# A change to a kernel

A Trainium2 kernel in raw Bass. Each change is traced through the code before it is run; then its result is given, and at the end why.

## The inputs

From the reference program:

~~~python
D_MODEL = 1024
BATCH = 1
SEQ = 256
DEPTH = 2
CHUNK = 64
N_META = 16
SB_HEADS = 8
SB_HEAD_DIM = 64
SB_WIDTH = SB_HEADS * SB_HEAD_DIM
CONV_CH = D_MODEL // 2
CONV_K = 31
D_FF = 2816
Q_BLOCK = 128
NORM_EPS = 1e-6
LN_EPS = 1e-5
IN_SIZES = [SB_WIDTH, SB_WIDTH, SB_WIDTH, CONV_CH, CONV_CH, D_MODEL, D_MODEL]
IN_SPLITS = [int(s) for s in np.cumsum(IN_SIZES)[:-1]]
IN_WIDTH = int(sum(IN_SIZES))
N_MIXERS = 4
RMS_EPS = 1e-6
D_FF_2 = ((8 * D_MODEL // 3 + 255) // 256) * 256
DA_HEAD_DIM = 64
DA_HEADS = D_MODEL // (2 * DA_HEAD_DIM)
DA_QBLOCK = 128
RT_HEADS = 4
RT_KEY_DIM = D_MODEL // RT_HEADS
RT_VAL_DIM = 2 * RT_KEY_DIM
RT_CHUNK = 128
SG_WIDTH = 3 * D_MODEL
SG_GROUPS = 8
SG_CHUNK = 128
LRU_WIDTH = ((4 * D_MODEL // 3 + 255) // 256) * 256
LRU_BLOCK = 128
LRU_BLOCKS = LRU_WIDTH // LRU_BLOCK
CONV_WIDTH = 4
RG_C = 8.0
_drawn_inputs = setup_inputs
def setup_inputs(seed=0):
    out = dict(first_inputs(seed))
    for name, value in second_inputs(seed + 1).items():
        if name != "x":
            out[name + "_2"] = value
    return out
def setup_inputs(seed=0):
    import zlib
    import numpy as np
    out = dict(_drawn_inputs(seed))
    spreads = {}
    factors = {'ffn1_norm_2': 3.791,
     'ffn2_norm_2': 5.923,
     'da_q_gain_2': 4.668,
     'da_k_gain_2': 5.247,
     'da_subln_2': 10.688,
     'rt_subln_2': 58.0}
    for name, (base, spread) in spreads.items():
        noise = np.random.default_rng([zlib.crc32(name.encode()), seed]).standard_normal(out[name].shape)
        drawn = base * np.exp(spread * noise) if base else spread * noise
        out[name] = __import__('jax').numpy.asarray(drawn.astype(out[name].dtype))
    for name, factor in factors.items():
        out[name] = (out[name] * factor).astype(out[name].dtype)
    return out
~~~

## The kernel

This version passes the check below. Parts that the changes do not touch are left out, as marked.

~~~python
import math
from contextlib import ExitStack
import numpy as np
import concourse.bass as bass
from concourse import mybir
D = 1024
KD = D // 128
META = 16
SEQ = 256
T = META + SEQ
FF = 2816
FT = FF // 128
HALF = FT // 2
K8 = KD * 128
K11 = HALF * 128
RING = 4
CONV_K = 31
CH = 4
SB_HEADS = 8
DA_HEADS = 8
RT_HEADS = 4
LAM_INIT = 0.8 - 0.6 * math.exp(0.0)
RMS_EPS = 1e-6
LN_EPS = 1e-5
PHASES = ["ffn", "mix", "ffn", "ffn", "mix", "ffn", "final", "ffn", "da", "ffn", "ffn", "rt", "ffn"]
FINAL = PHASES.index("final")
LAST_MIX = FINAL - 2
STREAM = {
# ... lines 29 to 34 left out
ACCS = {"ffn": 2 * FT, "mix": 36 + 16, "da": 24, "rt": 48, "final": 0}
# ... lines 36 to 38 left out
        out.append(dict(P=p, P8=p8, P11=p11, A=a, F=f))
# ... lines 40 to 49 left out
COLS = [c for kind in PHASES for count, c in STREAM[kind] for _ in range(count)]
LN_EXP, SILU = "natural_log_exp_and_others", "silu_and_others"
def first_col(y):
    return 0 if y <= LAST_MIX else META
def u_base(y):
    return KD * (y if y <= FINAL else y - 1)
S_TILES = [(0, 0, T), (128, T, T - 128), (256, T + T - 128, T - 256)]
SW = S_TILES[2][1] + S_TILES[2][2]
PLACE = [*range(12, 20), *range(4, 12), *range(0, 4), *range(28, 36), *range(20, 28)]
A_SLOT, B_SLOT, V_SLOT, Q_SLOT, K_SLOT, G_SLOT = 12, 16, 0, 4, 8, 20
CPAD = CONV_K - 1
DVE_CONV, DVE_TAPS, DVE_HEAD_TAPS = (0, 1), 2, 3
POOL_CONV, POOL_TAPS, POOL_HEAD_TAPS = (2, 3), 3, 2
FOUR_BANKS = 8 * (RT_HEADS + 1)
TAP_RING = 4
GATES_AT = [1] * 10 + [1, 0, 1, 0, 1, 0, 1, 1, 1, 0]
def gate_panels(half):
    n = sum(GATES_AT[:half])
    return range(20 + n, 20 + n + GATES_AT[half]) if half < len(GATES_AT) else range(0)
def build(nc, w8, w11, xT, small, cst, lam, outT):
    f32 = mybir.dt.float32
    f32r = mybir.dt.float32r
    ALU = mybir.AluOpType
    ACT = mybir.ActivationFunctionType
    AX = mybir.AxisListType
    ctx = ExitStack()
    with ctx:
        def sb(name, shape, dt=f32, where=None):
            return (where or ctx).enter_context(nc.sbuf_tensor(name, shape, dt))
        def sem(name):
            return ctx.enter_context(nc.semaphore(name))
        raw = sb("raw", [128, RING, K11])
        whi = sb("whi", [128, RING, K11], f32r)
        wlo = sb("wlo", [128, RING, K11], f32r)
# ... lines 84 to 88 left out
        R = sb("R", [128, T])
# ... lines 90 to 100 left out
        lam2 = sb("lam2", [128, 5])
        C0 = 2 * CH * (CONV_K + 3)
        def conv_w(l, c, k):
            return sgain[:, (l * CH + c) * (CONV_K + 3) + k:(l * CH + c) * (CONV_K + 3) + k + 1]
        q_raw, k_gain, sub_raw = (sgain[:, C0 + j:C0 + j + 1] for j in range(3))
        q_gain, sub_gain = lam2[:, 3:4], lam2[:, 4:5]
        def rt_gain(j):
            return sgain[:, C0 + 3 + j:C0 + 4 + j]
        with ExitStack() as area:
            hid_hi = sb("hid_hi", [128, FT, T], f32r, area)
            hid_lo = sb("hid_lo", [128, FT, T], f32r, area)
            gt = sb("gt", [128, 2, T], f32, area)
            up = sb("up", [128, 2, T], f32, area)
            sl = sb("sl", [128, 2, T], f32, area)
            pr = sb("pr", [128, 2, T], f32, area)
            R2 = sb("R2", [128, T], f32, area)
            sq2 = sb("sq2", [128, T], f32, area)
        with ExitStack() as area:
            proj = sb("proj", [128, 36, T], f32, area)
            cpad = sb("cpad", [128, CH, CPAD + T], f32, area)
            qk = sb("qk", [128, 16, T], f32r, area)
# ... lines 122 to 159 left out
        with ExitStack() as area:
# ... lines 161 to 168 left out
            rat = sb("rat", [128, 384], f32, area)
            rat_hi = sb("rat_hi", [128, 384], f32r, area)
            rat_lo = sb("rat_lo", [128, 384], f32r, area)
            ro = sb("ro", [128, 16, SEQ], f32, area)
            rosq = sb("rosq", [128, 4, SEQ], f32, area)
            rro = sb("rro", [128, SEQ], f32, area)
            rg = sb("rg", [128, 2, SEQ], f32, area)
            rsg = sb("rsg", [128, 2, SEQ], f32, area)
            rp = sb("rp", [128, 2, SEQ], f32, area)
            ry_hi = sb("ry_hi", [128, 16, SEQ], f32r, area)
            ry_lo = sb("ry_lo", [128, 16, SEQ], f32r, area)
        bank = [ctx.enter_context(nc.psum_tensor(f"bank{i}", [128, 512], f32)) for i in range(8)]
        NORM = bank[7]
        raw_loaded = [sem(f"raw_loaded{i}") for i in range(RING)]
        hi_ready, lo_ready, panel_used = sem("hi_ready"), sem("lo_ready"), sem("panel_used")
        a_evac = sem("a_evac")
        h_done, u_hi_ready, u_ready = sem("h_done"), sem("u_hi_ready"), sem("u_ready")
        sq_done, ssq_done = sem("sq_done"), sem("ssq_done")
        norm_full, log_done, R_ready, eps_set = (sem(s) for s in ("norm_full", "log_done", "R_ready", "eps_set"))
        gains_joined, R_joined = sem("gains_joined"), sem("R_joined")
        silu_done, prod_done = sem("silu_done"), sem("prod_done")
        hid_hi_ready, hid_ready = sem("hid_hi_ready"), sem("hid_ready")
        gain_loaded, const_loaded, const_r = (sem(s) for s in ("gain_loaded", "const_loaded", "const_r"))
        x_loaded = [sem(f"x_loaded{i}") for i in range(2)]
        lam_step, lam_exp, table_loaded, stored = (sem(s) for s in ("lam_step", "lam_exp", "table_loaded", "stored"))
        pad_done, b_gate, cin_done, tap_done, tap_product, pool_tap_done = (
            sem(s) for s in ("pad_done", "b_gate", "cin_done", "tap_done", "tap_product", "pool_tap_done"))
# ... lines 196 to 198 left out
        m_hi_ready, m_ready, gate_done = (sem(s) for s in ("m_hi_ready", "m_ready", "gate_done"))
# ... lines 200 to 225 left out
        r_silu, r_p_done, r_y_hi, r_y_ready = (sem(s) for s in ("r_silu", "r_p_done", "r_y_hi", "r_y_ready"))
        block = ctx.enter_context(nc.Block())
        def win(y):
            return slice(first_col(y), T)
        def width(y):
            return T - first_col(y)
        def products(pe, out, slot, k, x_hi, x_lo, first, last):
            w_h, w_l = whi[:, slot, k * 128:k * 128 + 128], wlo[:, slot, k * 128:k * 128 + 128]
            pe.matmul(out, w_h, x_hi, start=first, stop=False)
            pe.matmul(out, w_h, x_lo, start=False, stop=False)
            return pe.matmul(out, w_l, x_hi, start=False, stop=last)
        def act_split(act, n, it=0):
            if not isinstance(it, int) or n < PANELS:
                act.wait_ge(raw_loaded[n % RING], 16 * (n // RING + 1) + 16 * it)
                if n >= RING:
                    act.wait_ge(panel_used, n - RING + 1 + RING * it)
                act.activation(whi[:, n % RING, 0:COLS[n]], raw[:, n % RING, 0:COLS[n]],
                               ACT.Copy).then_inc(hi_ready, 1)
        def dve_split(dve, n, it=0):
            if not isinstance(it, int) or n < PANELS:
                dve.wait_ge(hi_ready, n + 1 + RING * it)
                dve.tensor_tensor(wlo[:, n % RING, 0:COLS[n]], raw[:, n % RING, 0:COLS[n]],
                                  whi[:, n % RING, 0:COLS[n]], ALU.subtract).then_inc(lo_ready, 1)
        def norm_gain(y, f):
            return both_gains[:, f:f + 1] if y == FINAL else gain[:, y, f:f + 1]
        def act_update(act, y, f):
            if y == FINAL + 1 or y == len(PHASES):
                return
            if y == FINAL and f == 0:
                act.wait_ge(gains_joined, 1)
            act.wait_ge(h_done, KD * y + f + 1)
            act.activation(u_hi[:, f, win(y)], h[:, f, win(y)], ACT.Copy,
                           scale=norm_gain(y, f)).then_inc(u_hi_ready, 1)
        def dve_update(dve, y, f):
            if y == FINAL + 1 or y == len(PHASES):
                return
            dve.wait_ge(u_hi_ready, u_base(y) + f + 1)
            dve.scalar_tensor_tensor(out=u_lo[:, f, win(y)], in0=h[:, f, win(y)],
                                     scalar=norm_gain(y, f), in1=u_hi[:, f, win(y)],
                                     op0=ALU.mult, op1=ALU.subtract).then_inc(u_ready, 1)
        def pool_update(pool, y):
            if y == FINAL + 1:
                for f in range(1, KD):
                    pool.wait_ge(sq_done, (KD - 1) * y + f)
                    pool.wait_ge(ssq_done, KD * y + f)
                    pool.tensor_tensor(ssq[:, win(y)], ssq[:, win(y)], (sq, sq2)[f % 2][:, win(y)],
                                       ALU.add).then_inc(ssq_done, 1)
                return
            for f in range(KD):
                pool.wait_ge(h_done, KD * y + f + 1)
                if f == 0:
                    if y > 0:
# ... lines 278 to 280 left out
                else:
# ... lines 282 to 285 left out
                    pool.tensor_tensor(ssq[:, win(y)], ssq[:, win(y)], sq[:, win(y)],
                                       ALU.add).then_inc(ssq_done, 1)
        def norm_step(t):
            return 0 if t <= RT_HEADS else 1
        def panel_bank(j):
            return j % (2 if j < FOUR_BANKS else 4)
        def pe_norm(pe, y):
            if y == 0:
                pe.wait_ge(gain_loaded, 32)
            pe.wait_ge(ssq_done, KD * (y + 1))
            pe.matmul(NORM[:, 0:width(y)], mean_d, ssq[:, win(y)],
                      start=True, stop=True).then_inc(norm_full, 1)
        def act_norm(act, y):
            act.preload_act_table_set(LN_EXP)
            act.wait_ge(norm_full, y + 1)
            act_rsqrt(act, (R2 if y == FINAL + 1 else R)[:, win(y)], NORM[:, 0:width(y)], rms_eps, log_done, y + 1, R_ready)
        def act_rsqrt(act, out, src, eps, log_done, count, done):
            act.activation(out, src, ACT.Ln, bias=eps).then_inc(log_done, 1)
            act.wait_ge(log_done, count)
            act.activation(out, out, ACT.Exp, scale=-0.5).then_inc(done, 1)
        def pool_tap(i):
            return POOL_CONV[i % len(POOL_CONV)], i // len(POOL_CONV)
        @block.sync
        def _(sp):
            def load_x(i):
                half = KD // 2
                sp.dma_start(proj[:, half * i:half * i + half, :],
                             xT[D // 2 * i:D // 2 * (i + 1), :].rearrange("(f p) t -> p f t", p=128))\
                  .then_inc(x_loaded[i], 16)
            load_x(0)
            load_x(1)
            def panels(n0, count, src, d0, cols):
                def group(it, empty=False):
                    for j in range(RING):
                        n = n0 + j
                        if not empty:
                            sp.wait_ge(lo_ready, n - RING + 1 + RING * it)
                        sp.dma_start(raw[:, n % RING, 0:cols], src[d0 + j + RING * it, :, :])\
                          .then_inc(raw_loaded[n % RING], 16)
# ... lines 325 to 339 left out
            for f in range(KD):
                sp.wait_ge(h_done, KD * len(PHASES) + f + 1)
                sp.dma_start(outT[f * 128:f * 128 + 128, :], h[:, f, META:T]).then_inc(stored, 16)
            sp.wait_ge(stored, 16 * KD)
        @block.tensor
        def _(pe):
            def ffn(y):
                b, N, W = BASE[y], width(y), win(y)
                slow = y == 0
                def gate_up(it, norm=False):
                    for j in range(RING):
                        n, g = b["P"] + j, b["A"] + j
                        pe.wait_ge(lo_ready, n + 1 + RING * it)
                        if g + RING * it >= RING if isinstance(it, int) else True:
                            pe.wait_ge(a_evac, g - 3 + RING * it)
                        for k in range(KD):
                            if norm and j == 0 and slow:
                                pe.wait_ge(u_ready, u_base(y) + k + 1)
                            elif norm and j == 0 and k in (0, KD - 2, KD - 1):
                                pe.wait_ge(u_ready, u_base(y) + (KD - 2 if k == 0 else k + 1))
                            mm = products(pe, bank[g % 4][:, 0:N], n % RING, k, u_hi[:, k, W],
                                          u_lo[:, k, W], k == 0, k == KD - 1)
                        mm.then_inc(panel_used, 1)
                        if norm and y == FINAL + 1 and j == 0:
                            pe_norm(pe, FINAL)
                        if norm and j == (3 if y == FINAL + 1 else 1 if slow else 0):
                            if y == FINAL + 1:
                                pe.wait_ge(R_ready, y)
                            pe_norm(pe, y)
                gate_up(0, norm=True)
                with pe.Fori(1, 2 * FT // RING) as it:
                    gate_up(it)
                out_proj(y, b["P"] + 2 * FT, 2, HALF, lambda k: (hid_hi[:, k, W], hid_lo[:, k, W]),
                         hid_ready, b["F"] + FT, N)
            def out_proj(y, n0, per_tile, tiles, x, ready, count, N, lag=3):
                group = RING // per_tile
                with pe.Fori(0, KD // group) as it:
                    for j in range(group):
                        pe.wait_ge(h_done, KD * (y + 1) + j - 1 + group * it)
                        for q in range(per_tile):
                            n = n0 + per_tile * j + q
                            pe.wait_ge(lo_ready, n + 1 + RING * it)
                            for k in range(tiles):
                                K, last = q * tiles + k, per_tile * tiles - 1
                                if j == 0 and (K == 0 or K > last - lag):
                                    pe.wait_ge(ready, count - (lag if K == 0 else last - K))
                                mm = products(pe, bank[4 + j % 2][:, 0:N], n % RING, k, *x(K),
                                              K == 0, K == last)
                            mm.then_inc(panel_used, 1)
            def mix(y, l):
                b = BASE[y]
                P, A = b["P"], b["A"]
                W2, N2 = win(y + 1), width(y + 1)
                flat = qk[:, :, :].rearrange("p a t -> p (a t)")
                def in_panel(j, it=0, cols=T):
                    pe.wait_ge(lo_ready, P + j + 1 + RING * it)
                    pe.wait_ge(a_evac, A + j - 3 + RING * it)
                    for k in range(KD):
                        if j == 0 and isinstance(it, int) and k in (0, KD - 2, KD - 1):
                            pe.wait_ge(u_ready, u_base(y) + (KD - 2 if k == 0 else k + 1))
                        mm = products(pe, bank[(A + j) % 4][:, 0:cols], (P + j) % RING, k, u_hi[:, k, T - cols:T],
                                      u_lo[:, k, T - cols:T], k == 0, k == KD - 1)
                    mm.then_inc(panel_used, 1)
                def scores(hd):
                    if hd == 0:
# ... lines 405 to 417 left out
                def transpose_v():
                    pe.wait_ge(const_loaded, CONST_LOADS * 16)
                    pe.wait_ge(a_evac, A + 20)
                    vf = proj[:, :, :].rearrange("p a t -> p (a t)")
                    for i, (bk, (s0, _, _)) in enumerate(zip((4, 5, 7), S_TILES)):
                        for f in range(4):
                            at = (V_SLOT + f) * T + s0
                            mm = pe.transpose(bank[bk][:, f * 128:f * 128 + 128], vf[:, at:at + 128], ident)
                        mm.then_inc(vt_full, 1)
# ... lines 427 to 461 left out
                for t in range(SB_HEADS + 2):
# ... lines 463 to 477 left out
                    if t == SB_HEADS:
                        pe.wait_ge(ls_done, SB_HEADS * (l + 1))
                        pe.wait_ge(ysum_step, 3 * (l + 1))
                        pe.matmul(bank[7][:, 0:N2], mean_512, sq[:, W2], start=True, stop=True).then_inc(mu_full, 1)
                    for j in gate_panels(2 * t + 1):
                        in_panel(j, cols=N2)
                    if t >= 2:
                        weighted_values(t - 2)
                for part in range(2):
                    for p in range(4):
# ... lines 488 to 492 left out
                        for ff in range(2):
                            g = A + 36 + 8 * part + 2 * p + ff
                            pe.wait_ge(a_evac, g - 3)
                            for k in range(4):
                                if part == 0 and p == 0 and ff == 0:
                                    pe.wait_ge(co_ready, CH * l + k + 1)
                                x_hi, x_lo = ((qk[:, k, W2], qk[:, KD + k, W2]),
                                              (ao_hi[:, k, W2], ao_lo[:, k, W2]))[part]
                                mm = products(pe, bank[g % 4][:, 0:N2], n % RING, 4 * ff + k, x_hi,
                                              x_lo, k == 0, k == 3)
                        mm.then_inc(panel_used, 1)
                out_proj(y, P + 44, 1, KD, lambda k: (qk[:, k, W2], qk[:, KD + k, W2]), m_ready,
                         KD * (l + 1), N2)
            def in_panel2(y, j):
                b = BASE[y]
                pe.wait_ge(lo_ready, b["P"] + j + 1)
                pe.wait_ge(a_evac, b["A"] + j - (1 if j < FOUR_BANKS + 2 else 3))
                for k in range(KD):
                    if j == 0 and k in (0, KD - 2, KD - 1):
                        pe.wait_ge(u_ready, u_base(y) + (KD - 2 if k == 0 else k + 1))
                    mm = products(pe, bank[panel_bank(j)][:, 0:SEQ], (b["P"] + j) % RING, k, u_hi[:, k, META:T],
                                  u_lo[:, k, META:T], k == 0, k == KD - 1)
                mm.then_inc(panel_used, 1)
            def da(y):
                b = BASE[y]
                def out_tiles(f0, f1, k0, k1):
# ... lines 519 to 521 left out
                    for f in range(f0, f1):
# ... lines 523 to 532 left out
                        if k1 == KD:
                            mm.then_inc(panel_used, 1)
                for t in range(DA_HEADS + 3):
                    if t < DA_HEADS:
# ... lines 537 to 539 left out
                    if 1 <= t <= DA_HEADS:
                        pe.wait_ge(d_sq_done, 2 * t)
                        pe.matmul(bank[4][:, :], mean_64, dsq[:, :, :].rearrange("p a t -> p (a t)"),
                                  start=True, stop=True).then_inc(d_qksum, 1)
                    if t >= 3:
                        hd = t - 3
# ... lines 546 to 597 left out
                for f in range(RING, KD):
# ... lines 599 to 602 left out
                    for k in range(KD):
                        mm = products(pe, bank[4 + f % 2][:, 0:SEQ], n % RING, k, dy_hi[:, k, :], dy_lo[:, k, :],
                                      k == 0, k == KD - 1)
                    mm.then_inc(panel_used, 1)
            def rt(y):
                b = BASE[y]
# ... lines 609 to 650 left out
                            mm.then_inc(r_av_full, 1)
                        if c == 7:
                            pe.wait_ge(r_osq, hd + 1)
                            if hd >= 1:
                                pe.wait_ge(r_ro_done, hd)
                            for f in range(4):
                                mm = pe.matmul(bank[7][:, 0:SEQ], mean_512, rosq[:, f, :], start=(f == 0),
                                               stop=(f == 3))
                            mm.then_inc(r_osum, 1)
                out_proj(y, b["P"] + 48, 2, KD, lambda k: (ry_hi[:, k, :], ry_lo[:, k, :]), r_y_ready,
                         16, SEQ, lag=6)
            layer = 0
            for y, kind in enumerate(PHASES):
                if kind == "ffn":
                    ffn(y)
                elif kind == "mix":
                    mix(y, layer)
                    layer += 1
                elif kind == "da":
# ... lines 670 to 673 left out
        def _(act):
# ... lines 675 to 683 left out
            for n in range(1, RING):
                act_split(act, n)
            act.wait_ge(eps_set, 3)
            def out_proj(y, n0, per_tile):
                for f in range(KD):
                    if per_tile == 1 and f < KD - 1:
                        act_split(act, n0 + f + RING)
                        act_update(act, y + 1, f)
                        continue
                    act_update(act, y + 1, f)
                    for q in range(per_tile):
                        act_split(act, n0 + per_tile * f + q + RING)
            def ffn(y):
                b, W = BASE[y], win(y)
                act_norm(act, y)
                def pair(it):
                    for p in range(2):
                        f, g, F = 2 * it + p, b["A"] + 2 * p, b["F"] + p
                        act.wait_ge(a_evac, g + 1 + RING * it)
                        act.activation(sl[:, p, W], gt[:, p, W], ACT.Silu).then_inc(silu_done, 1)
                        act_split(act, b["P"] + 2 * p + RING, it)
                        act_split(act, b["P"] + 2 * p + 1 + RING, it)
                        act.wait_ge(prod_done, F + 1 + 2 * it)
                        act.activation(hid_hi[:, f, W], pr[:, p, W], ACT.Copy).then_inc(hid_hi_ready, 1)
                act.preload_act_table_set(SILU)
                with act.Fori(0, FT // 2 - 1) as it:
                    pair(it)
                for p in range(2):
                    f = FT - 2 + p
                    n = b["P"] + 2 * f
                    act.wait_ge(a_evac, b["A"] + 2 * f + 1)
                    act.activation(sl[:, p, W], gt[:, p, W], ACT.Silu).then_inc(silu_done, 1)
                    act_split(act, n + RING)
                    act_split(act, n + 1 + RING)
                    act.wait_ge(prod_done, b["F"] + f + 1)
                    act.activation(hid_hi[:, f, W], pr[:, p, W], ACT.Copy).then_inc(hid_hi_ready, 1)
                out_proj(y, b["P"] + 2 * FT, 2)
            def mix(y, l):
                b = BASE[y]
                P, A, H = b["P"], b["A"], SB_HEADS * l
                W2, N2 = win(y + 1), width(y + 1)
                act_norm(act, y)
                f0, taps, first = T - N2, len(POOL_CONV) * CONV_K, len(POOL_CONV)
                state = {"tap": first}
                def tap_products(count):
# ... lines 729 to 740 left out
                for j in range(20):
# ... lines 742 to 746 left out
                    if 8 <= j < 16:
                        i = j - 8
                        act.wait_ge(a_evac, A + j + 1)
                        act.activation(qk[:, 8 + i if i < 4 else i - 4, :], proj[:, PLACE[j], :],
                                       ACT.Copy).then_inc(qk_hi_ready, 1)
                    if j >= 9:
                        tap_products(POOL_TAPS)
                act.preload_act_table_set(LN_EXP)
                def co_hi(c):
                    act.wait_ge(ysilu, CH * l + c + 1)
                    act.activation(qk[:, c, W2], proj[:, A_SLOT + c, W2], ACT.Copy).then_inc(co_hi_ready, 1)
                for t in range(SB_HEADS + 3):
                    if t < SB_HEADS:
# ... lines 760 to 830 left out
            def da(y):
                b = BASE[y]
                P, A = b["P"], b["A"]
                act_norm(act, y)
                def normed_hi(hd):
                    act.wait_ge(d_on_done, hd + 1)
                    act.activation(dy_hi[:, hd, :], don[:, :], ACT.Copy).then_inc(d_y_hi, 1)
                for t in range(DA_HEADS + 3):
                    if 2 <= t <= DA_HEADS + 1:
# ... lines 840 to 850 left out
                    if 1 <= t <= DA_HEADS:
                        act.wait_ge(d_vt_full, t)
                        act.activation(dv_hi[:, (t - 1) % 2, :], bank[2][:, 0:SEQ], ACT.Copy).then_inc(d_v_hi, 1)
                        act.wait_ge(d_qksum, t)
                        act_rsqrt(act, drq[:, :, :].rearrange("p a t -> p (a t)"), bank[4][:, :], rms_eps,
# ... lines 856 to 859 left out
                    if 1 <= t <= DA_HEADS:
                        act.wait_ge(d_n_done, 2 * t)
                        act.activation(dn_hi[:, :, :], dn[:, :, :], ACT.Copy).then_inc(d_n_hi, 1)
                    if t < DA_HEADS:
                        act_split(act, P + 3 * t + 1 + RING)
# ... lines 865 to 869 left out
                    if 2 <= t <= DA_HEADS + 1:
                        act.wait_ge(d_t_full, t - 1)
                        act.activation(dT_hi[:, :], bank[2][:, 0:384], ACT.Copy).then_inc(d_T_hi, 1)
                    if t >= 3:
                        act.wait_ge(d_osum, t - 2)
                        act_rsqrt(act, dro[:, :], bank[5][:, 0:SEQ], rms_eps, d_ro_log, t - 2, d_ro_done)
                normed_hi(DA_HEADS - 1)
                out_proj(y, P + 24, 1)
            def rt(y):
                b = BASE[y]
                P, A = b["P"], b["A"]
                act_norm(act, y)
                def gated_hi(j):
                    act.wait_ge(r_p_done, j + 1)
                    act.activation(ry_hi[:, j, :], rp[:, j % 2, :], ACT.Copy).then_inc(r_y_hi, 1)
                for t in range(RT_HEADS + 2):
                    for c in range(8):
                        j = 8 * (t - RT_HEADS) + c
                        if 2 <= t and c == norm_step(t):
                            act.wait_ge(r_osum, t - 1)
                            act_rsqrt(act, rro[:, :], bank[7][:, 0:SEQ], rms_eps, r_ro_log, t - 1, r_ro_done)
                        if 1 <= t <= RT_HEADS and c == 0:
                            hd = t - 1
                            if hd == 0:
# ... lines 894 to 904 left out
                        if t < RT_HEADS and c == 3:
                            act.wait_ge(a_evac, A + 8 * t + 4)
                            act.activation(rqk_hi[:, t % 2, :, :], rqk[:, t % 2, :, :], ACT.Copy).then_inc(r_qk_hi, 1)
                        if not 1 <= t <= RT_HEADS:
                            continue
                        hd = t - 1
                        if c == 0:
                            for i in range(2):
                                act.wait_ge(r_vt_full, 2 * hd + i + 1)
                                act.activation(rv_hi[:, i, :], bank[2 + i][:, :], ACT.Copy).then_inc(r_v_hi, 1)
                        if c == 1:
                            act.wait_ge(r_at_done, hd + 1)
                            act.activation(rat_hi[:, :], rat[:, :], ACT.Copy).then_inc(r_at_hi, 1)
                        if c == 5:
                            act.wait_ge(r_o_done, 2 * (hd + 1))
# ... lines 920 to 923 left out
            for y, kind in enumerate(PHASES):
# ... lines 925 to 929 left out
                elif kind == "final":
# ... lines 931 to 933 left out
                    for f in range(KD):
                        act.wait_ge(h_done, KD * (y + 1) + f + 1)
                        if f >= 3:
                            act.wait_ge(ssq_done, KD * (y + 1) + f - 1)
# ... lines 938 to 944 left out
        def _(dve):
# ... lines 946 to 949 left out
            for i in range(2):
                dve.wait_ge(x_loaded[i], 16)
                for f in range(half * i, half * i + half):
                    dve.tensor_copy(h[:, f, :], proj[:, f, :]).then_inc(h_done, 1)
                for f in range(half * i, half * i + half):
                    dve_update(dve, 0, f)
                    if f == KD - 3:
                        dve_split(dve, 0)
            for n in range(1, RING):
                dve_split(dve, n)
            dve.tensor_tensor(both_gains[:, :], gain[:, FINAL, :], gain[:, FINAL + 1, :], ALU.mult).then_inc(gains_joined, 1)
            def out_proj(y, n0, per_tile, factor, N, sources=None):
                W = win(y if N == width(y) else y + 1)
                for f in range(KD):
                    src = sources[f] if sources else bank[4 + f % 2][:, 0:N]
                    dve.wait_ge(panel_used, n0 + (f // 2 * 2 + 2 if sources and f < RING else per_tile * (f + 1)))
                    dve.scalar_tensor_tensor(out=h[:, f, W], in0=src, scalar=factor,
                                             in1=h[:, f, W], op0=ALU.mult, op1=ALU.add).then_inc(h_done, 1)
                    if per_tile == 1 and f > 0:
                        dve_update(dve, y + 1, f - 1)
                    if f == KD - 1:
                        dve_update(dve, y + 1, f)
                    for q in range(per_tile):
                        dve_split(dve, n0 + per_tile * f + q + RING)
                        if per_tile == 2 and q == 0 and f < KD - 1:
                            dve_update(dve, y + 1, f)
            def ffn(y):
                b, N, W = BASE[y], width(y), win(y)
                def tile(n, g, F, f, p, it, last):
                    it4, it2 = (RING * it, 2 * it) if not last else (0, 0)
                    dve.wait_ge(panel_used, n + 1 + it4)
                    dve.tensor_tensor(gt[:, p, W], bank[g % 4][:, 0:N], R[:, W], ALU.mult).then_inc(a_evac, 1)
                    dve.wait_ge(panel_used, n + 2 + it4)
                    dve.tensor_tensor(up[:, p, W], bank[(g + 1) % 4][:, 0:N], R[:, W], ALU.mult).then_inc(a_evac, 1)
                    dve_split(dve, n + RING, it)
                    dve.wait_ge(silu_done, F + 1 + it2)
                    dve.wait_ge(a_evac, g + 2 + it4)
                    dve.tensor_tensor(pr[:, p, W], sl[:, p, W], up[:, p, W], ALU.mult).then_inc(prod_done, 1)
                    dve_split(dve, n + 1 + RING, it)
                    dve.wait_ge(hid_hi_ready, F + 1 + it2)
                    dve.tensor_tensor(hid_lo[:, f, W], pr[:, p, W], hid_hi[:, f, W], ALU.subtract)\
                       .then_inc(hid_ready, 1)
                dve.wait_ge(R_ready, y + 1)
                if y == FINAL + 1:
                    dve.tensor_tensor(R[:, W], R[:, W], R2[:, W], ALU.mult).then_inc(R_joined, 1)
                    dve.wait_ge(R_joined, 1)
                with dve.Fori(0, FT // 2 - 1) as it:
                    for p in range(2):
                        tile(b["P"] + 2 * p, b["A"] + 2 * p, b["F"] + p, 2 * it + p, p, it, False)
                for p in range(2):
                    f = FT - 2 + p
                    tile(b["P"] + 2 * f, b["A"] + 2 * f, b["F"] + f, f, p, 0, True)
                out_proj(y, b["P"] + 2 * FT, 2, 0.5, N)
            def mix(y, l):
                b = BASE[y]
                P, A, H = b["P"], b["A"], SB_HEADS * l
# ... lines 1006 to 1008 left out
                def read_out(j):
                    dve.wait_ge(panel_used, P + j + 1)
                    cols = T if j < 20 else N2
                    src, dst = bank[(A + j) % 4][:, 0:cols], proj[:, PLACE[j], T - cols:T]
                    if 8 <= j < 12:
                        dve.scalar_tensor_tensor(out=dst, in0=src, scalar=64 ** -0.5, in1=R[:, :],
                                                 op0=ALU.mult, op1=ALU.mult).then_inc(a_evac, 1)
                    else:
                        dve.tensor_tensor(dst, src, R[:, T - cols:T], ALU.mult).then_inc(a_evac, 1)
                    dve_split(dve, P + j + RING)
                def taps(count):
                    total, f0 = len(DVE_CONV) * CONV_K, T - N2
                    for i in range(state["tap"], min(state["tap"] + count, total)):
                        c, k = DVE_CONV[i % len(DVE_CONV)], i // len(DVE_CONV)
                        if k == 0:
                            dve.wait_ge(cin_done, CH * l + c + 1)
                            dve.tensor_scalar(cacc[:, c, W2], cpad[:, c, f0:T], conv_w(l, c, 0),
                                              conv_w(l, c, CONV_K), ALU.mult, ALU.add).then_inc(tap_done, 1)
                        else:
                            dve.wait_ge(tap_done, total * l + i - len(DVE_CONV) + 1)
                            dve.scalar_tensor_tensor(out=cacc[:, c, W2], in0=cpad[:, c, f0 + k:k + T],
                                                     scalar=conv_w(l, c, k), in1=cacc[:, c, W2],
                                                     op0=ALU.mult, op1=ALU.add).then_inc(tap_done, 1)
                        state["tap"] = i + 1
                if l == 0:
# ... lines 1034 to 1139 left out
            def da(y):
                b = BASE[y]
                P, A, W = b["P"], b["A"], win(y)
# ... lines 1143 to 1145 left out
                def read_out(j, dst):
                    dve.wait_ge(panel_used, P + j + 1)
                    dve.tensor_tensor(dst, bank[j % 2][:, 0:SEQ], R[:, W], ALU.mult).then_inc(a_evac, 1)
                    dve_split(dve, P + j + RING)
                def normed_lo(hd):
                    dve.wait_ge(d_y_hi, hd + 1)
                    dve.tensor_tensor(dy_lo[:, hd, :], don[:, :], dy_hi[:, hd, :],
                                      ALU.subtract).then_inc(d_y_ready, 1)
                for t in range(DA_HEADS + 3):
# ... lines 1155 to 1171 left out
                    if 2 <= t <= DA_HEADS + 1:
# ... lines 1173 to 1182 left out
                        for i, (c0, w) in enumerate(((0, 128), (128, 256))):
                            dve.wait_ge(d_t1, 2 * hd + i + 1)
                            dve.scalar_tensor_tensor(out=da_[:, c0:c0 + w], in0=dp[:, 0, c0:c0 + w],
                                                     scalar=dst[:, 12 + 2 * i:13 + 2 * i], in1=dt1[:, c0:c0 + w],
                                                     op0=ALU.mult, op1=ALU.add).then_inc(d_a_done, 1)
                    if 1 <= t <= DA_HEADS:
                        hd = t - 1
                        dve.wait_ge(d_n_hi, hd + 1)
                        dve.tensor_tensor(dn_lo[:, :, :], dn[:, :, :], dn_hi[:, :, :], ALU.subtract).then_inc(d_n_ready, 1)
                    if t < DA_HEADS:
                        read_out(3 * t + 1, dqk[:, t % 2, 1, :])
                    if t < DA_HEADS:
                        read_out(3 * t + 2, dv[:, :])
                    if 1 <= t <= DA_HEADS:
# ... lines 1197 to 1200 left out
                        for m in range(2):
                            dve.scalar_tensor_tensor(out=dsc[:, m, :], in0=dist[:, :], scalar=-slopes[hd],
                                                     in1=bank[6 + m][:, 0:384], op0=ALU.mult,
                                                     op1=ALU.add).then_inc(d_sc_done, 1)
                        dve.wait_ge(d_sc_done, 2 * (hd + 1))
                        dve.tensor_reduce(dst[:, 0:2], dsc[:, :, 0:128], AX.X, ALU.max).then_inc(d_max_done, 1)
# ... lines 1207 to 1221 left out
            def rt(y):
                b = BASE[y]
                P, A, W = b["P"], b["A"], win(y)
                dve.wait_ge(R_ready, y + 1)
                def normed(f):
                    dve.scalar_tensor_tensor(out=ro[:, f, :], in0=ro[:, f, :], scalar=rt_gain(f), in1=rro[:, :],
                                             op0=ALU.mult, op1=ALU.mult).then_inc(r_on_done, 1)
                def gated(j):
                    dve.wait_ge(r_silu, j + 1)
                    dve.wait_ge(r_on_done, 4 * (j // 4 + 1))
                    dve.tensor_tensor(rp[:, j % 2, :], ro[:, j, :], rsg[:, j % 2, :], ALU.mult).then_inc(r_p_done, 1)
                def gated_lo(j):
                    dve.wait_ge(r_y_hi, j + 1)
                    dve.tensor_tensor(ry_lo[:, j, :], rp[:, j % 2, :], ry_hi[:, j, :], ALU.subtract).then_inc(r_y_ready, 1)
                for t in range(RT_HEADS + 2):
                    for c in range(8):
                        j = 8 * (t - RT_HEADS) + c
                        src = bank[panel_bank(8 * t + c)][:, 0:SEQ]
                        dve.wait_ge(panel_used, P + 8 * t + c + 1)
                        if t >= RT_HEADS:
                            dve.tensor_tensor(rg[:, c % 2, :], src, R[:, W], ALU.mult).then_inc(a_evac, 1)
                        elif c >= 4:
                            dve.tensor_tensor(rv[:, c - 4, :], src, R[:, W], ALU.mult).then_inc(a_evac, 1)
                        else:
                            dve.scalar_tensor_tensor(out=rqk[:, t % 2, c, :], in0=src,
# ... lines 1247 to 1253 left out
                        if t < RT_HEADS and c == 4:
                            dve.wait_ge(r_qk_hi, t + 1)
                            dve.tensor_tensor(rqk_lo[:, t % 2, :, :], rqk[:, t % 2, :, :], rqk_hi[:, t % 2, :, :],
                                              ALU.subtract).then_inc(r_qk_ready, 1)
                        if 2 <= t and c == norm_step(t):
                            hd = t - 2
# ... lines 1260 to 1267 left out
                        if c == 1:
# ... lines 1269 to 1271 left out
                            for i in range(2):
                                dve.wait_ge(r_v_hi, 2 * hd + i + 1)
                                dve.tensor_tensor(rv_lo[:, i, :], bank[2 + i][:, :], rv_hi[:, i, :],
                                                  ALU.subtract).then_inc(r_v_ready, 1)
                        if c == 2:
                            dve.wait_ge(r_at_hi, hd + 1)
                            dve.tensor_tensor(rat_lo[:, :], rat[:, :], rat_hi[:, :], ALU.subtract).then_inc(r_at_ready, 1)
                        if c == 5:
                            dve.wait_ge(r_av_full, hd + 1)
# ... lines 1281 to 1371 left out
GAINS = len(PHASES) * KD
SMALLS = 2 * CH * (CONV_K + 3) + 3 + 16
CONST_LOADS = 3
def tables():
    p = np.arange(128)[:, None]
    c = np.arange(128)[None, :]
    one = np.ones((128, 128))
    parts = [one / D, one / 512, one / 128, (p // 64 == c // 64) / 64.0, p == c, one, p > c]
    parts += [(np.arange(w)[None, :] - p > 0) for _, _, w in S_TILES]
    far = 1e30
    for d in (p - c, 128 + p - np.arange(256)[None, :],
              np.arange(256)[None, :] - p, c - p):
        parts.append(np.where(d >= 0, d, far))
    return np.ascontiguousarray(np.concatenate([np.asarray(x, np.float64) for x in parts], 1), np.float32)
def kernel(**inputs):
# ... lines 1387 to 1391 left out
    def panels(w, tiles):
        K, F = w.shape
        parts = K // 128 // tiles
        return w.reshape(parts, tiles, 128, F // 128, 128).transpose(3, 0, 2, 1, 4)            .reshape(F // 128 * parts, 128, tiles * 128)
    def pairs(w):
        q = panels(w, 4)
        return q.reshape(q.shape[0] // 2, 2, 128, 512).transpose(0, 2, 1, 3).reshape(-1, 128, 1024)
    p8, p11 = [], []
    def feed_forward(gate, up, down):
        p8.append(_np.stack([panels(gate, 8), panels(up, 8)], 1).reshape(-1, 128, K8))
        p11.append(panels(down, HALF))
# ... lines 1403 to 1422 left out
    def column(v):
        return v.reshape(-1, 128).T
# ... lines 1425 to 1431 left out
    small += [_np.tile(x["da_q_gain_2"][0], 2)[:, None], _np.tile(x["da_k_gain_2"][0], 2)[:, None],
# ... lines 1433 to 1442 left out
    args = [nc.dram_tensor(n, a.shape, _mybir.dt.from_np(a.dtype), kind="ExternalInput").ap() for n, a in arrays.items()]
    out = nc.dram_tensor("outT", (D, SEQ), _mybir.dt.float32, kind="ExternalOutput").ap()
# ... lines 1445 to 1448 left out
~~~

## The check

Each version is built for the chip and then run in the instruction-level simulator with its race detector on. The run must end, and the outputs must be finite and agree with the reference within bounds. A version can fail by a data race, a semaphore race, a deadlock, NaN or inf, wrong values, a read of memory that it has not written, or a refusal by the build. The simulator fills memory that was never written with NaN and refuses most reads of bytes that still belong to an earlier tile.

## Change 1, to the kernel above

~~~diff
--- before.py
+++ after.py
@@ -107,8 +107,7 @@
         def rt_gain(j):
             return sgain[:, C0 + 3 + j:C0 + 4 + j]
         with ExitStack() as area:
-            hid_hi = sb("hid_hi", [128, FT, T], f32r, area)
-            hid_lo = sb("hid_lo", [128, FT, T], f32r, area)
+            hid = sb("hid", [128, FT, 2, T], f32r, area)
             gt = sb("gt", [128, 2, T], f32, area)
             up = sb("up", [128, 2, T], f32, area)
             sl = sb("sl", [128, 2, T], f32, area)
@@ -175,14 +174,14 @@
             rg = sb("rg", [128, 2, SEQ], f32, area)
             rsg = sb("rsg", [128, 2, SEQ], f32, area)
             rp = sb("rp", [128, 2, SEQ], f32, area)
-            ry_hi = sb("ry_hi", [128, 16, SEQ], f32r, area)
-            ry_lo = sb("ry_lo", [128, 16, SEQ], f32r, area)
+            ry = sb("ry", [128, 16, 2, SEQ], f32r, area)
         bank = [ctx.enter_context(nc.psum_tensor(f"bank{i}", [128, 512], f32)) for i in range(8)]
         NORM = bank[7]
         raw_loaded = [sem(f"raw_loaded{i}") for i in range(RING)]
         hi_ready, lo_ready, panel_used = sem("hi_ready"), sem("lo_ready"), sem("panel_used")
         a_evac = sem("a_evac")
         h_done, u_hi_ready, u_ready = sem("h_done"), sem("u_hi_ready"), sem("u_ready")
+        h_half = sem("h_half")
         sq_done, ssq_done = sem("sq_done"), sem("ssq_done")
         norm_full, log_done, R_ready, eps_set = (sem(s) for s in ("norm_full", "log_done", "R_ready", "eps_set"))
         gains_joined, R_joined = sem("gains_joined"), sem("R_joined")
@@ -234,6 +233,10 @@
             pe.matmul(out, w_h, x_hi, start=first, stop=False)
             pe.matmul(out, w_h, x_lo, start=False, stop=False)
             return pe.matmul(out, w_l, x_hi, start=False, stop=last)
+        def both_products(pe, out, slot, k, x, first, last):
+            w_h, w_l = whi[:, slot, k * 128:k * 128 + 128], wlo[:, slot, k * 128:k * 128 + 128]
+            pe.matmul(out[:, 0:2 * SEQ], w_h, x, start=first, stop=False, skip_group_check=True)
+            return pe.matmul(out[:, 0:SEQ], w_l, x[:, 0, :], start=False, stop=last, skip_group_check=True)
         def act_split(act, n, it=0):
             if not isinstance(it, int) or n < PANELS:
                 act.wait_ge(raw_loaded[n % RING], 16 * (n // RING + 1) + 16 * it)
@@ -369,7 +372,7 @@
                 gate_up(0, norm=True)
                 with pe.Fori(1, 2 * FT // RING) as it:
                     gate_up(it)
-                out_proj(y, b["P"] + 2 * FT, 2, HALF, lambda k: (hid_hi[:, k, W], hid_lo[:, k, W]),
+                out_proj(y, b["P"] + 2 * FT, 2, HALF, lambda k: hid[:, k, :, W],
                          hid_ready, b["F"] + FT, N)
             def out_proj(y, n0, per_tile, tiles, x, ready, count, N, lag=3):
                 group = RING // per_tile
@@ -383,8 +386,11 @@
                                 K, last = q * tiles + k, per_tile * tiles - 1
                                 if j == 0 and (K == 0 or K > last - lag):
                                     pe.wait_ge(ready, count - (lag if K == 0 else last - K))
-                                mm = products(pe, bank[4 + j % 2][:, 0:N], n % RING, k, *x(K),
-                                              K == 0, K == last)
+                                if per_tile == 2 and N == SEQ:
+                                    mm = both_products(pe, bank[4 + j % 2], n % RING, k, x(K), K == 0, K == last)
+                                else:
+                                    mm = products(pe, bank[4 + j % 2][:, 0:N], n % RING, k, x(K)[:, 0, :],
+                                                  x(K)[:, 1, :], K == 0, K == last)
                             mm.then_inc(panel_used, 1)
             def mix(y, l):
                 b = BASE[y]
@@ -501,7 +507,7 @@
                                 mm = products(pe, bank[g % 4][:, 0:N2], n % RING, 4 * ff + k, x_hi,
                                               x_lo, k == 0, k == 3)
                         mm.then_inc(panel_used, 1)
-                out_proj(y, P + 44, 1, KD, lambda k: (qk[:, k, W2], qk[:, KD + k, W2]), m_ready,
+                out_proj(y, P + 44, 1, KD, lambda k: qk[:, k::KD, W2], m_ready,
                          KD * (l + 1), N2)
             def in_panel2(y, j):
                 b = BASE[y]
@@ -657,7 +663,7 @@
                                 mm = pe.matmul(bank[7][:, 0:SEQ], mean_512, rosq[:, f, :], start=(f == 0),
                                                stop=(f == 3))
                             mm.then_inc(r_osum, 1)
-                out_proj(y, b["P"] + 48, 2, KD, lambda k: (ry_hi[:, k, :], ry_lo[:, k, :]), r_y_ready,
+                out_proj(y, b["P"] + 48, 2, KD, lambda k: ry[:, k, :, :], r_y_ready,
                          16, SEQ, lag=6)
             layer = 0
             for y, kind in enumerate(PHASES):
@@ -704,7 +710,7 @@
                         act_split(act, b["P"] + 2 * p + RING, it)
                         act_split(act, b["P"] + 2 * p + 1 + RING, it)
                         act.wait_ge(prod_done, F + 1 + 2 * it)
-                        act.activation(hid_hi[:, f, W], pr[:, p, W], ACT.Copy).then_inc(hid_hi_ready, 1)
+                        act.activation(hid[:, f, 0, W], pr[:, p, W], ACT.Copy).then_inc(hid_hi_ready, 1)
                 act.preload_act_table_set(SILU)
                 with act.Fori(0, FT // 2 - 1) as it:
                     pair(it)
@@ -716,7 +722,7 @@
                     act_split(act, n + RING)
                     act_split(act, n + 1 + RING)
                     act.wait_ge(prod_done, b["F"] + f + 1)
-                    act.activation(hid_hi[:, f, W], pr[:, p, W], ACT.Copy).then_inc(hid_hi_ready, 1)
+                    act.activation(hid[:, f, 0, W], pr[:, p, W], ACT.Copy).then_inc(hid_hi_ready, 1)
                 out_proj(y, b["P"] + 2 * FT, 2)
             def mix(y, l):
                 b = BASE[y]
@@ -881,7 +887,7 @@
                 act_norm(act, y)
                 def gated_hi(j):
                     act.wait_ge(r_p_done, j + 1)
-                    act.activation(ry_hi[:, j, :], rp[:, j % 2, :], ACT.Copy).then_inc(r_y_hi, 1)
+                    act.activation(ry[:, j, 0, :], rp[:, j % 2, :], ACT.Copy).then_inc(r_y_hi, 1)
                 for t in range(RT_HEADS + 2):
                     for c in range(8):
                         j = 8 * (t - RT_HEADS) + c
@@ -960,6 +966,23 @@
             dve.tensor_tensor(both_gains[:, :], gain[:, FINAL, :], gain[:, FINAL + 1, :], ALU.mult).then_inc(gains_joined, 1)
             def out_proj(y, n0, per_tile, factor, N, sources=None):
                 W = win(y if N == width(y) else y + 1)
+                if per_tile == 2 and N == SEQ:
+                    halves = KD * sum(k in ("ffn", "rt") and first_col(i) > 0 for i, k in enumerate(PHASES[:y]))
+                    for f in range(KD):
+                        src = bank[4 + f % 2]
+                        dve.wait_ge(panel_used, n0 + 2 * (f + 1))
+                        dve.scalar_tensor_tensor(out=h[:, f, W], in0=src[:, SEQ:2 * SEQ], scalar=factor,
+                                                 in1=h[:, f, W], op0=ALU.mult, op1=ALU.add).then_inc(h_half, 1)
+                        if f < KD - 1:
+                            dve_split(dve, n0 + 2 * f + RING)
+                        dve.wait_ge(h_half, halves + f + 1)
+                        dve.scalar_tensor_tensor(out=h[:, f, W], in0=src[:, 0:SEQ], scalar=factor,
+                                                 in1=h[:, f, W], op0=ALU.mult, op1=ALU.add).then_inc(h_done, 1)
+                        if f == KD - 1:
+                            dve_split(dve, n0 + 2 * f + RING)
+                        dve_split(dve, n0 + 2 * f + 1 + RING)
+                        dve_update(dve, y + 1, f)
+                    return
                 for f in range(KD):
                     src = sources[f] if sources else bank[4 + f % 2][:, 0:N]
                     dve.wait_ge(panel_used, n0 + (f // 2 * 2 + 2 if sources and f < RING else per_tile * (f + 1)))
@@ -987,7 +1010,7 @@
                     dve.tensor_tensor(pr[:, p, W], sl[:, p, W], up[:, p, W], ALU.mult).then_inc(prod_done, 1)
                     dve_split(dve, n + 1 + RING, it)
                     dve.wait_ge(hid_hi_ready, F + 1 + it2)
-                    dve.tensor_tensor(hid_lo[:, f, W], pr[:, p, W], hid_hi[:, f, W], ALU.subtract)\
+                    dve.tensor_tensor(hid[:, f, 1, W], pr[:, p, W], hid[:, f, 0, W], ALU.subtract)\
                        .then_inc(hid_ready, 1)
                 dve.wait_ge(R_ready, y + 1)
                 if y == FINAL + 1:
@@ -1232,7 +1255,7 @@
                     dve.tensor_tensor(rp[:, j % 2, :], ro[:, j, :], rsg[:, j % 2, :], ALU.mult).then_inc(r_p_done, 1)
                 def gated_lo(j):
                     dve.wait_ge(r_y_hi, j + 1)
-                    dve.tensor_tensor(ry_lo[:, j, :], rp[:, j % 2, :], ry_hi[:, j, :], ALU.subtract).then_inc(r_y_ready, 1)
+                    dve.tensor_tensor(ry[:, j, 1, :], rp[:, j % 2, :], ry[:, j, 0, :], ALU.subtract).then_inc(r_y_ready, 1)
                 for t in range(RT_HEADS + 2):
                     for c in range(8):
                         j = 8 * (t - RT_HEADS) + c
~~~

### Trace

1. The hunks in order.
 - SBUF: `hid_hi`, `hid_lo` become `hid` [128, FT, 2, T].
 - SBUF: `ry_hi`, `ry_lo` become `ry` [128, 16, 2, SEQ]. New semaphore `h_half`.
 - New `both_products`: one 512-column matmul, then one 256-column matmul, in one bank.
 - PE `ffn`: the lambda gives `hid[:, k, :, W]`.
 - PE `out_proj`: with `per_tile == 2 and N == SEQ` it calls `both_products` on bank 4 or 5; otherwise `products` on `x(K)[:, 0, :]` and `x(K)[:, 1, :]`.
 - PE `mix`: lambda `qk[:, k::KD, W2]`. PE `rt`: lambda `ry[:, k, :, :]`.
 - ACT `pair`, ACT tail, ACT `gated_hi`: renamed outputs only.
 - DVE `out_proj`: a new branch with two adds per tile, `h_half`, and a new order of `dve_split` and `dve_update`.
 - DVE `tile` and `gated_lo`: renamed operands.

2. Sizes and aliasing. `hid` is 22·2·272·4 = 47872 bytes per partition, equal to 2·23936, so `gt` and what follows keep their addresses. `ry` is likewise 16·2·256·4 = 32768. Could the new interleaving collide with another area's readers? A new `hid` write follows `prod_done`, which follows a gate panel, whose product waits `u_ready` up to `u_base(y) + k + 1` for k = 7. That needs `h_done` for every tile of the preceding update, hence the end of its output products. Early writers in left-out lines cannot be judged.

3. Renames. Writers are `hid[:, f, 0, W]` (ACT) and `hid[:, f, 1, W]` (DVE); the PE reads `hid[:, k, :, W]` behind `pe.wait_ge(ready, ...)`, which counts `hid_ready`, the low-half write. For `ry`, `r_y_ready` counts `gated_lo`, which waits `r_y_hi`. Both halves are written under the new names before their read.

4. `qk[:, k::KD, W2]` on a middle dimension of 16 selects k and k+8 for every k in 0..7. Index 0 is the old `qk[:, k, W2]`, index 1 the old `qk[:, KD + k, W2]`. `mix` has `per_tile` 1, so it takes the `products` arm.

5. Which phases take the new arm? `first_col(y)` is 0 for y ≤ 4, so y = 0, 2, 3 have N = 272 and stay on `products`. N = 256 holds for `ffn` at y = 5, 7, 9, 10, 12 and the `rt` output at y = 11. The first is y = 5.

6. `both_products` arithmetic. The first matmul writes 512 fp32 columns, exactly one 2 KiB bank, with moving data [128, 2, 256]. The Trainium skill's PSUM page says a start-flag matmul clears the bits of the whole bank; at K = 0 all 512 columns are then written. Later K values accumulate. Columns 0:256 collect w_h·hi + w_l·hi, columns 256:512 collect w_h·lo. The second operation has `start=False` on columns whose bits are set, so it adds. Whether the builder accepts a 3-D moving operand against a 2-D output of equal count is not shown; no finding rests on it.

7. DVE additions. The first adds `src[:, SEQ:2 * SEQ]` into `h[:, f, W]`, the second adds `src[:, 0:SEQ]`. Each has a single PSUM tensor input. The read-after-write on `h` is guarded by `dve.wait_ge(h_half, halves + f + 1)`. For `halves`: y = 5 gives 0, y = 7 gives 8, y = 9 gives 16, y = 10 gives 24, y = 11 gives 32, y = 12 gives 40; each such phase adds 8. The counts agree.

8. Bank reuse. Tile f on the PE waits `h_done` ≥ 8(y+1) + f − 1, so tiles up to f−2 are finished, including both reads, because `h_done` follows the second add and that one waited for the first. Bank 4 or 5 is safe.

9. Neighbours of the added instructions. The new branch for f < 7 is: first add, `dve_split(dve, n0 + 2 * f + RING)`, wait on `h_half`, second add with `.then_inc(h_done, 1)`. Previously `h_done` was incremented before either split. Does the split now depend on something that itself needs this `h_done`? `dve_split` begins with `dve.wait_ge(hi_ready, n + 1 + ...)`, so at f = 0 it needs `hi_ready` ≥ n0 + 5.

10. Who produces that `hi_ready`? `act_split` of panel n0 + 4. ACT `out_proj` is unchanged. With `per_tile` 2 its first arm is skipped, and the order is `act_update(act, y + 1, f)` followed by `act_split(act, n0 + per_tile * f + q + RING)`. So panel n0 + 4 is split after `act_update(act, y + 1, 0)`.

11. Could ACT have split panel n0 + 4 earlier? With n0 = P + 44, the ACT tail's last tile has f = 21, n = P + 42, and it splits n + 4 = P + 46 and n + 5 = P + 47, that is n0 + 2 and n0 + 3. Therefore `hi_ready` stands at n0 + 4 when ACT enters `out_proj`, one short of n0 + 5.

12. Does `act_update` return early at y = 5? Its argument is 6, equal to `FINAL`; the early return covers only 7 and 13. It waits `gains_joined` ≥ 1, which DVE raised at the start, and then `act.wait_ge(h_done, KD * y + f + 1)` with y = 6, f = 0: 49. Before this output projection `h_done` is 8 from the input copies plus 8 for each of phases 0 to 4, making 48. The forty-ninth increment is the DVE second add of tile 0 in phase 5.

13. The cycle on real numbers: DVE, before increment 49, waits for `hi_ready` n0 + 5. ACT, before the increment to n0 + 5, waits for `h_done` 49. Both queues run their waits in program order, and no shown increment breaks the loop. The panel number is well below the total, as seven phases remain, so the `n < PANELS` test does not skip the split. The PE can run tile 1 into bank 5 (its wait is 48) but stops at tile 2, which needs `h_done` 49. Data already loaded into `raw` cannot help, since the missing event is the ACT copy.

14. Remaining places. At f = 7 the split comes after `h_done`, so that trip has no such cycle. A `mix` projection does `act_split` before `act_update`, but it does not take the new branch. At y = 12 `act_update` returns early, so that phase would not block; it is never reached.

15. Weighing. The accumulation, the two-half sum, the bank reuse and the `h_half` counts close. The ordering of step 13 does not: the wait inside `dve_split` precedes the `h_done` increment that its producer awaits, on every schedule, first at phase 5, tile 0. No racing access is found ahead of it. The forecast is that DVE and ACT will wait on each other for ever.

Verdict before the run: it deadlocks (chance of passing: 3 in 100).

### Result

The version deadlocked.

~~~text
DeadlockException: Deadlock detected!
simulate(): machine quiescent with 18 timeline(s) still parked — deadlock:
  core 0 I-11266: parked on SemWait { wait: SyncWait { sync_type: semaphore, id: 108, ant_name: Some("h_done"), wait_mode: sem_ge_imm, wait_value: Some(49), wait_reg: None }, receive_overhead_ns: 8 }
  core 0 I-14474: parked on SemWait { wait: SyncWait { sync_type: semaphore, id: 104, ant_name: Some("hi_ready"), wait_mode: sem_ge_imm, wait_value: Some(333), wait_reg: None }, receive_overhead_ns: 7 }
  core 0 I-16872: parked on SemWait { wait: SyncWait { sync_type: semaphore, id: 108, ant_name: Some("h_done"), wait_mode: sem_ge_imm, wait_value: Some(49), wait_reg: None }, receive_overhead_ns: 8 }
[cut]
~~~

## Trying a fix

Step 13 found this cycle. With n0 = 328, `hi_ready` 333 is DVE's first interposed split; ACT must pass `h_done` 49 before supplying it. The cut list names no engines. ACT should copy the first panel before `act_update`; this keeps DVE's split between the two adds.

~~~diff
--- before.py
+++ after.py
@@ -697,7 +697,8 @@
                         act_update(act, y + 1, f)
                         continue
-                    act_update(act, y + 1, f)
                     for q in range(per_tile):
                         act_split(act, n0 + per_tile * f + q + RING)
+                        if q == 0:
+                            act_update(act, y + 1, f)
             def ffn(y):
                 b, W = BASE[y], win(y)
~~~

The first ACT split of tile f needs panel use n0 + 2f + 1 and a load freed by an earlier DVE split, neither of which needs that tile's `h_done`. The second split stays behind the update, where DVE also consumes it. Split counts keep their order. The main risk is a fault first reached after phase 5, such as a group check on bank 4 or 5, or a hazard in left-out lines; the closed cycle outweighs it. Chance of passing: 85 in 100.

The patched version passed the check.

The run confirms that the cycle is gone, and no second fault showed, in the simulator only: the patched version was not run on a chip. The patch cures the fault and keeps the split between DVE's two adds. It reorders more than the fault needs: in the 272-column phases, at f = 7 and on the last trip with `per_tile` 1, `act_update` now also follows a panel copy. No run tested those trips alone.

## Why change 1 failed

The deciding rule comes from the code: each queue meets its waits in program order, and no printed line makes another increment that would break the cycle. The first kernel was protected because DVE's `out_proj` incremented `h_done` before either split of a tile, so ACT could pass `act_update` and then copy the panel. The Trainium skill's hang page lists unsatisfiable semaphore waits as a hang cause, so a chip would hang too (not run).

The trace in hindsight. Steps 9 to 13 decided it and hold. The patched version settles step 6's open doubt: the builder accepts the 3-D moving operand, and the split sum gives values within the check's bounds. It also supports steps 2, 7 and 8 on slots, `h_half` counts and bank reuse, in the simulator only. Step 2 left early writers in omitted lines open, and the pass shows no fault there. Step 14's claim that phase 12 would not block was not tested with ACT's old order; the code supports it, because `act_update` returns at `len(PHASES)`. Step 14's remark that a `mix` projection does `act_split` before `act_update` is too broad: it holds for f < 7, while at f = 7 ACT's old order was the update first. Nothing in the verdict rested on it.

To carry over. When a change puts a wait ahead of an increment on one engine, find the engine that produces the awaited count and check whether its own queue must first wait for that very increment, directly or through further engines. Work out the values for the first trip, and for any later trip whose order differs.
